# A change to a kernel

A Trainium2 kernel in Tile. Each change is traced through the code before it is run; then its result is given, and at the end why.

## The inputs

From the reference program:

~~~python
D_MODEL = 1024
BATCH = 1
SEQ = 1024
DEPTH = 1
CTX_LEN = 256
GRID_W = 64
D_SSM = D_MODEL
SSM_HEADDIM = 64
SSM_HEADS = D_SSM // SSM_HEADDIM
SSM_GROUPS = 2
D_STATE = 128
D_CONV = 5
CHUNK = 128
D_POOL = D_MODEL
POOL_WINDOWS = (2, 4, 8, 16)
POOL_GROUP = D_POOL // len(POOL_WINDOWS)
D_MIX = D_SSM + D_POOL
D_XBC = D_SSM + 2 * SSM_GROUPS * D_STATE
D_IN_PROJ = D_SSM + D_XBC + 2 * SSM_HEADS + D_POOL
D_FF = 4 * D_MODEL
EPS = 1e-6
IN_SPLITS = (D_SSM, D_SSM + D_XBC, D_SSM + D_XBC + 2 * SSM_HEADS)
kernel_name = "hybrid_ssd_pool_dit_block"
_first_inputs = setup_inputs
_narrow_inputs = setup_inputs
~~~

The reference program's inputs, by name, type and shape:

~~~text
x: float32 [1, 1024, 1024]
c: float32 [1, 1024]
ctx: float32 [1, 256, 1024]
c_ctx: float32 [1024]
w_ada: float32 [1, 1024, 6144]
b_ada: float32 [1, 6144]
pre_mix_g: float32 [1, 1024]
post_mix_g: float32 [1, 1024]
pre_mlp_g: float32 [1, 1024]
post_mlp_g: float32 [1, 1024]
w_in: float32 [1, 1024, 3616]
conv_w: float32 [1, 5, 1536]
conv_b: float32 [1, 1536]
dt_bias: float32 [1, 2, 16]
a_log: float32 [1, 2, 16]
d_skip: float32 [1, 16]
ssm_norm_w: float32 [1, 1024]
pool_w: float32 [1, 4, 256, 256]
pool_scale: float32 [1, 1024]
w_out: float32 [1, 2048, 1024]
w_mlp1: float32 [1, 1024, 4096]
w_mlp2: float32 [1, 4096, 1024]
~~~

## The kernel

This version passes the check below. Parts that the changes do not touch are left out, as marked.

~~~python
from contextlib import ExitStack
import numpy as np
import concourse.bass as bass
import concourse.tile as tile
from concourse import mybir
F32 = mybir.dt.float32
F32R = mybir.dt.float32r
AF = mybir.ActivationFunctionType
ALU = mybir.AluOpType
PSUM = bass.MemoryType.PSUM
DRAM = bass.MemoryType.DRAM
P = 128
KT = 8
T = 1024
TB = 512
TC = 256
NB = T // TB
NCL = T // P
NCC = TC // P
H = 16
GW = 64
GR = T // GW
EPS = 1e-6
WINDOWS = (2, 4, 8, 16)
_VEC = {}
_NV = 0
for _name, _n in (
    ("cc", 16), ("b_ada", 48), ("pre_mix_g", 8), ("post_mix_g", 8), ("pre_mlp_g", 8),
    ("post_mlp_g", 8), ("conv_w", 60), ("conv_b", 12), ("ssm_w", 8), ("pool_s", 8), ("d_skip", 8),
):
    _VEC[_name] = (_NV, _NV + _n)
    _NV += _n
_MATS = ("ident", "U", "L", "SU", "SL", "ones", "c1024", "c512", "sel")
PX, PB, PC, PZ, PU = 0, 8, 10, 12, 20
# ... lines 35 to 43 stand in the diff
    psy = ctx.enter_context(tc.tile_pool(name="psy", bufs=1, space=PSUM))
    psm = ctx.enter_context(tc.tile_pool(name="psm", bufs=2, space=PSUM))
    poolA = ctx.enter_context(tc.tile_pool(name="poolA", bufs=4))
    wp = ctx.enter_context(tc.tile_pool(name="wp", bufs=2))
    def dense_ps(name):
        return psd.tile([P, TB], F32, tag="d", name=name)
    def pair_ps(name):
        return psm.tile([P, 2, TB], F32, tag="m", name=name)
    def misc_ps(name):
# ... lines 53 to 62 stand in the diff
    sy.dma_start(mats, A["mats"])
    M = {n: mats[:, i, :] for i, n in enumerate(_MATS)}
# ... lines 65 to 73 stand in the diff
        tt(lo[:, :k], raw[:, :k], hi[:, :k].bitcast(F32), ALU.subtract)
        return hi, lo
    W = A["w_in"]
    order = [W[PB], W[PB + 1]] + [W[PX + m] for m in range(8)]
# ... lines 78 to 86 stand in the diff
    for q in range(4):
        if q:
# ... lines 89 to 103 stand in the diff
        fetch(i + 2)
        return loaded[i]
    def mm3(out, w, rhs, k0=0, kn=KT, rk0=0, start=True, stop=True, cols=None):
        whi, wlo = w
        rhi, rlo = rhs
        c = slice(None) if cols is None else cols
        for k in range(kn):
            a, b = whi[:, k0 + k, :], wlo[:, k0 + k, :]
            r, s = rhi[:, rk0 + k, c], rlo[:, rk0 + k, c]
            pe.matmul(out, a, r, start=start and k == 0, stop=False)
            pe.matmul(out, a, s, start=False, stop=False)
            pe.matmul(out, b, r, start=False, stop=stop and k == kn - 1)
    def split(src, hi, lo):
# ... lines 117 to 145 stand in the diff
            tt(q, r, r, ALU.mult)
            stt(q, q, -0.5, v, ALU.mult, ALU.mult)
            stt(r, q, 1.5, r, ALU.add, ALU.mult)
# ... lines 149 to 162 stand in the diff
    hctx = new_pool(esR, "hctx", 1, side="right")
    hc_hi = hctx.tile([P, KT, TC], F32R, name="hc_hi")
    hc_lo = hctx.tile([P, KT, TC], F32R, name="hc_lo")
# ... lines 166 to 172 stand in the diff
    for j in range(4):
        for hf in range(2):
# ... lines 175 to 180 stand in the diff
        sy.dma_start(x_t, A["xT"][b])
        xb.append(x_t)
    wdt = const.tile([P, KT, 32], F32, name="wdt")
# ... lines 184 to 202 stand in the diff
                      start=True, stop=True)
        for half in range(2):
            tt(
                ada1[:, half * 8 + 2 * j : half * 8 + 2 * j + 2, :],
                pt[:, 4 * half : 4 * half + 4].rearrange("p (a b) -> p a b", b=2),
                V("b_ada", half * 8 + 2 * j, 2).unsqueeze(2).broadcast_to([P, 2, 2]),
                ALU.add,
            )
        stt(
            G1[:, 2 * j : 2 * j + 2, :],
            ada1[:, 8 + 2 * j : 8 + 2 * j + 2, :],
            1.0,
            V("pre_mix_g", 2 * j, 2).unsqueeze(2).broadcast_to([P, 2, 2]),
            ALU.add,
            ALU.mult,
# ... lines 218 to 233 stand in the diff
                          h_lo[b][:, k, :], st0)
                if k % 2:
                    yield
    def step(g, n=1):
        for _ in range(n):
            next(g, None)
    esS = ctx.enter_context(ExitStack())
    ssd = new_pool(esS, "ssd", 1)
    w_l = ssd.tile([P, 2, NCL, H], F32, name="w_l")
    et_l = ssd.tile([P, NCL, 2, H], F32, name="et_l")
    LH = ssd.tile([P, KT, 2, P], F32R, name="LH")
    RH = [ssd.tile([P, TB], F32R, name=f"RH{i}") for i in range(2)]
# ... lines 246 to 254 stand in the diff
    rows_d = dram.tile([H, 2, NCL, P], F32, name="rows_d")
# ... lines 256 to 261 stand in the diff
        ps = dense_ps("dt_ps")
        for k in range(KT):
            g = k % 4
            o = ps[32 * g : 32 * g + 32, :n]
            pe.matmul(o, wdt[:, k, :], hl[0][:, k, :].bitcast(F32), start=k < 4, stop=False)
        for k in range(KT):
            g = k % 4
            o = ps[32 * g : 32 * g + 32, :n]
            pe.matmul(o, wdt[:, k, :], hl[1][:, k, :].bitcast(F32), start=False, stop=k >= 4)
        act(out, ps[:, :n], AF.Copy)
    def dt_chain(raws, nch, w_o, et_o, lat, pool):
# ... lines 273 to 279 left out
        for c0 in range(0, nch, 4):
            nc_ = min(4, nch - c0)
            pt = misc_ps("dtT")
            for c in range(nc_):
                pe.transpose(pt[:, c * P : (c + 1) * P], raws[:, (c0 + c) * P : (c0 + c + 1) * P], M["ident"])
            pv = pt[:, : nc_ * P].rearrange("p (c g d h) -> p d g c h", g=4, d=2, h=H)
            for d in range(2):
                o = v[:, d, c0 : c0 + nc_]
                tt(o, pv[:, d, 0], dtb[:, d].unsqueeze(1).broadcast_to([P, nc_, H]), ALU.add)
                for g in range(1, 4):
                    tt(o, pv[:, d, g], o, ALU.add)
        e, s, q, p, dt = new("e"), new("s"), new("q"), new("p"), new("dt")
        act(fl(q), fl(v), AF.Abs)
        act(fl(e), fl(q), AF.Exp, scale=-1.0)
        yield
        ve.tensor_scalar(out=fl(s), in0=fl(e), scalar1=2.0, scalar2=None, op0=ALU.add)
        ve.reciprocal(out=fl(s), in_=fl(s))
        stt(fl(s), fl(e), 2.0, fl(s), ALU.mult, ALU.mult)
        stt(fl(q), fl(s), 0.25, fl(s), ALU.mult, ALU.mult)
        ve.tensor_scalar(out=fl(p), in0=fl(q), scalar1=1.0 / 17.0, scalar2=None, op0=ALU.mult)
# ... lines 300 to 306 left out
        if lat:
            ve.tensor_scalar(out=fl(e), in0=fl(dt), scalar1=1e-37, scalar2=None, op0=ALU.max)
            act(fl(q), fl(e), AF.Ln)
            pa = pair_ps("rows")
# ... lines 311 to 327 left out
            for hh in range(2):
                for d in range(2):
                    g = 2 * hh + d
                    for b in range(NB):
                        src = lh_d[hh::2, d, 4 * b : 4 * b + 4].rearrange("m c l t -> (c l) m t")
                        gp.dma_start(LH[32 * g + 2 : 32 * g + 18, :, b], src)
        pb = misc_ps("suf")
        pe.matmul(pb[:, 0:nn], M["SU"], dA[:, 0], start=True, stop=True)
        pe.matmul(pb[:, nn : 2 * nn], M["SL"], dA[:, 1], start=True, stop=True)
        pe.matmul(pb[:, 2 * nn : 4 * nn], M["ones"], fl(dA), start=True, stop=True)
        act(fl(w_o), pb[:, : 2 * nn], AF.Exp)
        if lat:
            pbt = pb[:, 2 * nn : 4 * nn].rearrange("p (d c h) -> p d c h", d=2, h=H)
            act(et_o[:, :, 0], pbt[:, 0], AF.Exp)
            for c in range(nch):
                act(et_o[:, c, 1], pbt[:, 1, nch - 1 - c], AF.Exp)
        else:
            act(fl(et_o), pb[:, 2 * nn : 4 * nn], AF.Exp)
        tt(fl(w_o), fl(w_o), fl(dt), ALU.mult)
    def conv_taps(pad, n, i, out, center=None):
        w0, _ = _VEC["conv_w"]
        def wc(j):
            return vec[:, w0 + i * 5 + j : w0 + i * 5 + j + 1]
        if center is None:
            ve.tensor_scalar(out=out, in0=pad[:, 2 : 2 + n], scalar1=wc(2), scalar2=V("conv_b", i, 1),
                             op0=ALU.mult, op1=ALU.add)
        for j in (0, 1, 3, 4):
            stt(out, pad[:, j : j + n], wc(j), out, ALU.mult, ALU.add)
    def conv_center(ps, i, out):
        w0, _ = _VEC["conv_w"]
        act(out, ps, AF.Identity, bias=V("conv_b", i, 1), scale=vec[:, w0 + i * 5 + 2 : w0 + i * 5 + 3])
    hc = (hc_hi, hc_lo)
    esC = ctx.enter_context(ExitStack())
    cp = new_pool(esC, "cp", 1)
    padc = cp.tile([P, 10, TC + 4], F32, name="padc")
    ve.memset(padc[:, :, 0:2], 0.0)
    ve.memset(padc[:, :, TC + 2 : TC + 4], 0.0)
    Bc = cp.tile([P, 2, NCC, P], F32, name="Bc")
    xn = x_norm()
    step(xn)
    for i in range(10):
        w = next_piece()
# ... lines 370 to 376 stand in the diff
        pass
    esR.close()
    ssb = new_pool(esS, "ssb", 1, side="right")
    Btok = ssb.tile([P, 2, NCL, P], F32, name="Btok")
    Cf = ssb.tile([P, 2, T], F32, name="Cf")
    CB = ssb.tile([P, 2, NCL, P], F32, name="CB")
    def ctx_work():
        ch = dt_chain(dtr_c, NCC, w_c, et_c, False, cp)
        step(ch)
        fs = {}
        def feat(i):
            f = cp.tile([P, TC], F32, tag="cfeat", name="cfeat", bufs=3)
            conv_taps(padc[:, i], TC, (8, 9, 0, 1, 2, 3, 4, 5, 6, 7)[i], f)
            act(f, f, AF.Silu)
            fs[i] = f
        def flip(i):
            f = fs.pop(i)
            pt = misc_ps("cT")
            for c in range(NCC):
                pe.transpose(pt[:, c * P : (c + 1) * P], f[:, c * P : (c + 1) * P], M["ident"])
            if i < 2:
                act(Bc[:, i].rearrange("p a b -> p (a b)"), pt[:, :TC], AF.Copy)
                return
            m = i - 2
            xt = cp.tile([P, TC], F32, tag="cxt", name="cxt", bufs=2)
            act(xt, pt[:, :TC], AF.Copy)
            xw = cp.tile([P, 2, NCC, P], F32, tag="cxw", name="cxw", bufs=3)
            for d in range(2):
                tt(
                    xw[:, d].rearrange("p c (h q) -> p c h q", h=2),
                    xt.rearrange("p (c h q) -> p c h q", c=NCC, h=2),
                    w_c[:, d, :, 2 * m : 2 * m + 2].unsqueeze(3).broadcast_to([P, NCC, 2, 64]),
                    ALU.mult,
# ... lines 410 to 444 left out
    def dense_blocks(w, evict, order_=(0, 1)):
        for b in order_:
            ps = dense_ps("dn")
            mm3(ps, w, hb[b])
            evict(b, ps)
# ... lines 450 to 467 left out
    for i in range(4):
# ... lines 469 to 471 left out
        def ev(b, ps):
            act(pad[:, 2 + b * TB : 2 + (b + 1) * TB], ps, AF.Copy)
            conv_center(ps, 8 + i, out[:, b * TB : (b + 1) * TB])
# ... lines 475 to 484 left out
    for _ in lat_dt:
        pass
    for _ in cw:
        pass
    def bc_group(g):
        for half in range(2):
            cs_ = slice(half * 4, half * 4 + 4)
            pt = misc_ps("BT")
            for c in range(4):
                cc = half * 4 + c
# ... lines 495 to 497 left out
            for c in range(4):
                cc = half * 4 + c
# ... lines 500 to 507 left out
    xp = new_pool(es1, "xp", 1)
# ... lines 509 to 512 left out
    def xs_tokens(m, f):
        xt = xp2.tile([P, NCL, P], F32, tag="xst", name="xst")
        xw = xp.tile([P, NCL, 2, P], F32, tag="xw", name="xw")
        pt = pair_ps("xT")
        for half in range(2):
            for c in range(4):
                cc = half * 4 + c
                pe.transpose(pt[:, half, c * P : (c + 1) * P], f[:, cc * P : (cc + 1) * P], M["ident"])
            cs_ = slice(half * 4, half * 4 + 4)
# ... lines 522 to 530 left out
    def xs_states(m, xw):
# ... lines 532 to 535 left out
        for j0 in (0, 4):
# ... lines 537 to 542 left out
            for j in js:
                prev_s = S0 if j == 0 else S[:, j - 1]
                tt(
                    S[:, j].rearrange("p d (h q) -> p d h q", h=2),
                    prev_s.rearrange("p d (h q) -> p d h q", h=2),
                    et_l[:, j, :, 2 * m : 2 * m + 2].unsqueeze(3).broadcast_to([P, 2, 2, 64]),
                    ALU.mult,
                )
                tt(S[:, j].rearrange("p d q -> p (d q)"), S[:, j].rearrange("p d q -> p (d q)"),
                   st[:, j - j0], ALU.add)
        return S0, S
    def state_in(S, d, cc):
        j = cc - 1 if d == 0 else NCL - 2 - cc
        return S[0][:, d] if j < 0 else S[1][:, j, d]
    def load_rows(m, b):
        rh = RH[(2 * m + b) % 2]
        bs = slice(4 * b, 4 * b + 4)
        for l in range(2):
            gp.dma_start(rh[l : P : 32, :], rh_d[2 * m : 2 * m + 2, :, l, bs, :].rearrange("h d c t -> (h d) (c t)"))
        E = xp2.tile([P, 2, TB], F32, tag="E", name="E")
        for hh in range(2):
            sy.dma_start(
                E[hh * 64 : (hh + 1) * 64].rearrange("p d (c t) -> p d c t", t=P),
                rows_d[2 * m + hh : 2 * m + hh + 1, :, bs, :].broadcast_to([64, 2, 4, P]),
            )
        return rh, E
    def decays(m, b, rh, D, hh):
        pa = pair_ps("arg")
        for d, mask in ((0, NSL), (1, NSU)):
# ... lines 572 to 578 stand in the diff
        for hh in range(2):
            tt(D[:, hh, 0], D[:, hh, 0],
               CB[:, g, 4 * b : 4 * b + 4].rearrange("p c t -> p (c t)"), ALU.mult)
    def off_out(m, b, S, E):
        g = m // 4
        po = pair_ps("off")
        for c in range(4):
            cc = b * 4 + c
            for d in range(2):
                pe.matmul(po[:, d, c * P : (c + 1) * P], state_in(S, d, cc), Cf[:, g, cc * P : (cc + 1) * P],
                          start=True, stop=True)
        tt(E, po, E, ALU.mult)
        tt(E[:, 0], E[:, 0], E[:, 1], ALU.add)
    def y_out(m, b, D, E, xt, xsf, zs):
        yp = psy.tile([P, TB], F32, tag="y", name="y")
        for c in range(4):
            cc = b * 4 + c
            for hh in range(2):
                sl = slice(hh * 64, hh * 64 + 64)
                pe.matmul(yp[sl, c * P : (c + 1) * P], xt[:, cc, sl], D[:, hh, 0, c * P : (c + 1) * P],
                          start=True, stop=True)
        bs = slice(b * TB, (b + 1) * TB)
        stt(xsf[:, bs], xsf[:, bs], V("d_skip", m, 1), yp, ALU.mult, ALU.add)
# ... lines 602 to 607 stand in the diff
        if pv is not None:
            pf, pzs, pxt, pS = pv
            rh0, E0 = load_rows(q, 0)
            rh1, E1 = load_rows(q, 1)
            D = xp.tile([P, 2, 2, TB], F32, tag="D", name="D")
            act(E0, E0, AF.Exp)
            decays(q, 0, rh0, D, 0)
        if m < 8:
            w = next_piece()
            f = xp2.tile([P, T], F32, tag="xsf", name="xsf")
            def ev(b, ps):
                act(pad[:, 2 + b * TB : 2 + (b + 1) * TB], ps, AF.Copy)
                conv_center(ps, m, f[:, b * TB : (b + 1) * TB])
            dense_blocks(w, ev, (0,))
        if pv is not None:
# ... lines 623 to 628 stand in the diff
        if pv is not None:
            y_out(q, 0, D, E0, pxt, pf, pzs)
            act(pzs[:, TB:], pzs[:, TB:], AF.Silu)
        if m < 8:
            act(f, f, AF.Silu)
            w = next_piece()
            zs = xp2.tile([P, T], F32, tag="zs", name="zs")
            dense_blocks(w, lambda b, ps: act(zs[:, :TB], ps, AF.Silu), (0,))
            xt, xw = xs_tokens(m, f)
        if pv is not None:
            D = xp.tile([P, 2, 2, TB], F32, tag="D", name="D")
            act(E1, E1, AF.Exp)
            decays(q, 1, rh1, D, 0)
            decays(q, 1, rh1, D, 1)
            off_out(q, 1, pS, E1)
            mats_y(q, 1, D)
        if m < 8:
            dense_blocks(w, lambda b, ps: act(zs[:, TB:], ps, AF.Copy), (1,))
        if pv is not None:
            y_out(q, 1, D, E1, pxt, pf, pzs)
        if m < 8:
            S = xs_states(m, xw)
# ... lines 651 to 822 stand in the diff
        ps = dense_ps("m1")
# ... lines 824 to 830 stand in the diff
                 poolB.tile([P, KT, TB], F32R, tag="B", name="hid_lo")) for b in range(NB)]
    hid = new_hid()
    n1 = mix_norm(1)
# ... lines 834 to 841 stand in the diff
        w = next_piece()
        mlp1(w, 1, m, hid, t3)
    esO.close()
    mlp = new_pool(ctx, "mlp", 1)
    acc = [mlp.tile([P, KT, TB], F32, name=f"acc{b}") for b in range(NB)]
    def accumulate(ps, b, m, cols, first):
        if first:
            act(acc[b][:, m, cols], ps, AF.Copy)
        else:
            tt(acc[b][:, m, cols], acc[b][:, m, cols], ps, ALU.add)
    full = slice(0, TB)
    for q in range(4):
        if q:
            hid = new_hid()
            for m in range(8):
                w = next_piece()
                for b in range(NB):
                    mlp1(w, b, m, hid, mlp)
        if q == 3:
            break
        for m in range(8):
            w = next_piece()
            for b in range(NB):
                ps = dense_ps("m2")
                mm3(ps, w, hid[b])
                accumulate(ps, b, m, full, q == 0)
    wq = []
    for half in range(2):
        wq.append((poolA.tile([P, 4, KT, P], F32R, tag="A", name="wq_hi"),
# ... lines 871 to 898 stand in the diff
    step(parts[0])
    step(parts[2])
    step(parts[1])
    step(parts[2])
def _pieces(w):
    k, n = w.shape
    return np.ascontiguousarray(w.reshape(k // P, P, n // P, P).transpose(2, 1, 0, 3))
def _cols(v):
    return np.ascontiguousarray(v.reshape(-1, P).T)
def _layout(x, c, ctx, c_ctx, w_ada, b_ada, pre_mix_g, post_mix_g, pre_mlp_g, post_mlp_g, w_in,
            conv_w, conv_b, dt_bias, a_log, d_skip, ssm_norm_w, pool_w, pool_scale, w_out, w_mlp1,
            w_mlp2):
    f = np.float32
    a = {}
    a["xT"] = np.ascontiguousarray(x[0].T.reshape(KT, P, NB, TB).transpose(2, 1, 0, 3))
    a["ctxT"] = np.ascontiguousarray(ctx[0].T.reshape(KT, P, TC).transpose(1, 0, 2))
    vec = [
        np.stack([_cols(c[0]), _cols(c_ctx)], axis=2).reshape(P, 16),
        _cols(b_ada[0]), _cols(pre_mix_g[0]), _cols(post_mix_g[0]), _cols(pre_mlp_g[0]),
        _cols(post_mlp_g[0]),
# ... lines 919 to 924 left out
    mats = {
        "ident": np.eye(P), "U": i[:, None] <= i[None, :], "L": i[:, None] >= i[None, :],
        "SU": i[:, None] > i[None, :], "SL": i[:, None] < i[None, :], "ones": np.ones((P, P)),
        "c1024": np.full((P, P), 1 / (32 * 1024)), "c512": np.full((P, P), 1 / (32 * 512)),
        "sel": (i[:, None] % 32) == i[None, :],
    }
    a["mats"] = np.stack([np.asarray(mats[n], f) for n in _MATS], axis=1)
# ... lines 932 to 946 left out
    for wd in WINDOWS:
# ... lines 948 to 972 left out
~~~

## The check

Each version is built for the chip and then run in the instruction-level simulator with its race detector on. The run must end, and the outputs must be finite and agree with the reference within bounds. A version can fail by a data race, a semaphore race, a deadlock, NaN or inf, wrong values, a read of memory that it has not written, or a refusal by the build. The simulator fills memory that was never written with NaN and refuses most reads of bytes that still belong to an earlier tile. Tile gives a tile its slot at its first write; tiles of one tag take their slots in the order in which the code first writes them, while other ready work may be reordered; a deadlock over slots is found when the kernel is built. The race detector takes semaphore waits and drains, with what follows from them, as order. Queue order serves between TensorE's matmuls and transposes, except in the row-tile case below; on another engine it does not order a compute instruction's write after an earlier compute instruction's read, whatever the distance. It also counts as data races, when nothing orders them, two engines on one PSUM bank and 32-partition quadrant, reads included; two matmuls from different row tiles of one tiling mode into one bank and quadrant; and two Pool instructions in which different Q7 cores both read or both write the same 16 partitions, the cores being counted from each operand's start partition. A wait on an engine's compute instruction covers its earlier compute instructions. Most reads of SBUF or PSUM bytes last written under another tensor's name are refused, padding included.

## Change 1, to the kernel above

~~~diff
--- before.py
+++ after.py
@@ -35,9 +35,15 @@
 def hybrid_block(ctx, tc, A):
     nc = tc.nc
     ve, ac, gp, pe, sy = nc.vector, nc.scalar, nc.gpsimd, nc.tensor, nc.sync
+    class Pool:
+        def __init__(self, stack, name, bufs, width=TB, **kw):
+            kw.setdefault("reuse_waits", "tile")
+            self.pool = stack.enter_context(tc.tile_pool(name=name, bufs=bufs, **kw))
+            self.width = width
+        def tile(self, *a, **kw):
+            return self.pool.tile(*a, **kw)
     def new_pool(stack, name, bufs, **kw):
-        kw.setdefault("reuse_waits", "tile")
-        return stack.enter_context(tc.tile_pool(name=name, bufs=bufs, **kw))
+        return Pool(stack, name, bufs, **kw)
     const = ctx.enter_context(tc.tile_pool(name="const", bufs=1))
     dram = ctx.enter_context(tc.tile_pool(name="dram", bufs=1, space=DRAM))
     psd = ctx.enter_context(tc.tile_pool(name="psd", bufs=3, space=PSUM))
@@ -53,10 +59,15 @@
         return pair_ps(name)[:, 0]
     def stt(out, in0, s, in1, op0, op1):
         ve.scalar_tensor_tensor(out=out, in0=in0, scalar=s, in1=in1, op0=op0, op1=op1)
+    def stt_acc(out, a, b, total):
+        ve.scalar_tensor_tensor(out=out, in0=a, scalar=1.0, in1=b, op0=ALU.mult, op1=ALU.mult,
+                                accum_out=total)
     def tt(out, a, b, op, eng=ve):
         eng.tensor_tensor(out=out, in0=a, in1=b, op=op)
     def act(out, in_, f, bias=0.0, scale=1.0):
-        ac.activation(out=out, in_=in_, func=f, bias=bias, scale=scale)
+        return ac.activation(out=out, in_=in_, func=f, bias=bias, scale=scale)
+    def ln_exp_tables():
+        tc.keep_in_program_order(ac.preload_act_table_set("natural_log_exp_and_others"))
     vec = const.tile([P, _NV], F32, name="vec")
     sy.dma_start(vec, A["vec"])
     mats = const.tile([P, len(_MATS), P], F32, name="mats")
@@ -65,9 +76,11 @@
     def V(name, i=0, n=None):
         a, b = _VEC[name]
         return vec[:, a + i : (b if n is None else a + i + n)]
-    def load_piece(src, k=KT):
+    def load_raw(src, k=KT):
         raw = wp.tile([P, KT, P], F32, tag="raw", name="raw")
         sy.dma_start(raw[:, :k], src)
+        return raw, k
+    def split_raw(raw, k=KT):
         hi = wp.tile([P, KT, P], F32R, tag="whi", name="whi")
         act(hi[:, :k], raw[:, :k], AF.Copy)
         lo = wp.tile([P, KT, P], F32R, tag="wlo", name="wlo")
@@ -78,9 +91,11 @@
     order += [W[PB], W[PB + 1], W[PC], W[PC + 1]]
     for m in range(8):
         order += [W[PX + m], W[PZ + m]]
-    for gi in (3, 2, 1, 0):
-        order += [W[PU + 2 * gi], W[PU + 2 * gi + 1], ("pool", gi)]
-    order += [A["w_out"][1, 0], A["w_out"][1, 1], A["w_out"][0, 0], A["w_out"][0, 1]]
+    for gi in range(3):
+        order += [W[PU + 2 * gi], W[PU + 2 * gi + 1]]
+    order += [A["w_out"][0, 0], A["w_out"][0, 1], W[PU + 6], W[PU + 7]]
+    order += [("pool", gi) for gi in range(4)]
+    order += [A["w_out"][1, 0], A["w_out"][1, 1]]
     for m in (2, 3, 4, 5, 6, 7, 4, 5, 6, 7):
         order += [A["w_out"][1, m], A["w_out"][0, m]]
     order += [A["w_mlp1"][m] for m in range(8)] * 2
@@ -89,15 +104,19 @@
             order += [A["w_mlp1"][q * 8 + m] for m in range(8)]
         if q < 3:
             order += [A["w_mlp2"][q, m] for m in range(8)]
-    loaded = []
+    raws, loaded = [], []
     used = [0]
+    def fetch_raw(upto):
+        while len(raws) < min(upto, len(order)):
+            src = order[len(raws)]
+            if isinstance(src, tuple):
+                raws.append(load_raw(A["pool_w"][src[1]].rearrange("p m k c -> p (m k) c"), 4))
+            else:
+                raws.append(load_raw(src))
     def fetch(upto):
         while len(loaded) < min(upto, len(order)):
-            src = order[len(loaded)]
-            if isinstance(src, tuple):
-                loaded.append(load_piece(A["pool_w"][src[1]].rearrange("p m k c -> p (m k) c"), 4))
-            else:
-                loaded.append(load_piece(src))
+            fetch_raw(len(loaded) + 1)
+            loaded.append(split_raw(*raws[len(loaded)]))
     def next_piece():
         i = used[0]
         used[0] += 1
@@ -117,29 +136,32 @@
         act(hi, src, AF.Copy)
         tt(lo, src, hi.bitcast(F32), ALU.subtract)
     class SumSq:
-        def __init__(self, n, nk, name):
+        def __init__(self, n, nk, name, pool):
             self.pair = pair_ps(name)
             self.ps = self.pair[:, 0]
-            self.n, self.nk, self.k, self.q = n, nk, 0, []
-        def add(self, src, pool):
-            sq = pool.tile([P, TB], F32, tag="sq", name="sq", bufs=4)
-            act(sq[:, : self.n], src, AF.Square)
+            self.n, self.nk, self.k, self.q, self.pool = n, nk, 0, [], pool
+        def tmp(self):
+            return self.pool.tile([P, self.pool.width], F32, tag="sq", name="sq", bufs=4)[:, : self.n]
+        def add(self, src, later=False):
+            sq = self.tmp()
+            act(sq, src, AF.Square)
             self.q.append(sq)
-            if len(self.q) == 4:
-                for g in range(4):
-                    pe.matmul(self.ps[32 * g : 32 * g + 32, : self.n], M["ones"][:, :32],
-                              self.q[g][:, : self.n], start=self.k == 0, stop=self.k + 4 == self.nk)
-                self.q = []
-                self.k += 4
-        def rstd(self, comb, pool):
+            if len(self.q) == 4 and not later:
+                self.round()
+        def round(self):
+            for g in range(4):
+                pe.matmul(self.ps[32 * g : 32 * g + 32, : self.n], M["ones"][:, :32], self.q[g],
+                          start=self.k == 0, stop=self.k + 4 == self.nk)
+            self.q = []
+            self.k += 4
+        def rstd(self, comb):
             n = self.n
-            part = pool.tile([P, TB], F32, tag="sq", name="part", bufs=4)[:, :n]
+            part = self.tmp()
             act(part, self.ps[:, :n], AF.Copy)
             tot = self.pair[:, 1]
             pe.matmul(tot[:, :n], M[comb], part, start=True, stop=True)
-            v = pool.tile([P, TB], F32, tag="sq", name="rs_v", bufs=4)[:, :n]
-            r = pool.tile([P, TB], F32, tag="rs_r", name="rs_r", bufs=1)[:, :n]
-            q = pool.tile([P, TB], F32, tag="sq", name="rs_q", bufs=4)[:, :n]
+            v, q = self.tmp(), self.tmp()
+            r = self.pool.tile([P, self.pool.width], F32, tag="rs_r", name="rs_r", bufs=1)[:, :n]
             ve.tensor_scalar(out=v, in0=tot[:, :n], scalar1=EPS, scalar2=None, op0=ALU.add)
             act(q, v, AF.Ln)
             act(r, q, AF.Exp, scale=-0.5)
@@ -149,14 +171,14 @@
             return r
     def modulated(src, r, G, sh, hi, lo, pool):
         n = src.shape[-1]
-        t = pool.tile([P, TB], F32, tag="modt", name="modt", bufs=2)[:, :n]
+        t = pool.tile([P, pool.width], F32, tag="modt", name="modt", bufs=2)[:, :n]
         stt(t, src, G, r, ALU.mult, ALU.mult)
         act(hi, t, AF.Identity, bias=sh)
         stt(lo, t, sh, hi.bitcast(F32), ALU.add, ALU.subtract)
     ada1 = const.tile([P, 16, 2], F32, name="ada1")
     G1 = const.tile([P, 8, 2], F32, name="G1")
     ada2 = const.tile([P, 32], F32, name="ada2")
-    cs = const.tile([P, 8, 2], F32, name="cs")
+    cs = const.tile([P, 8, 32], F32, name="cs")
     dtb = const.tile([P, 2, H], F32, name="dtb")
     aneg = const.tile([P, 2, H], F32, name="aneg")
     esR = ctx.enter_context(ExitStack())
@@ -166,7 +188,9 @@
     st0 = new_pool(esR, "st0", 1, side="right")
     esW = ctx.enter_context(ExitStack())
     stW = new_pool(esW, "stW", 1, side="right")
-    act(cs.rearrange("p a b -> p (a b)"), V("cc"), AF.Silu)
+    gp.memset(cs, 0.0)
+    act(cs[:, :, 0:2], V("cc").rearrange("p (a b) -> p a b", b=2), AF.Silu)
+    ln_exp_tables()
     xc = stW.tile([P, KT, TC], F32, name="xc")
     sy.dma_start(xc, A["ctxT"])
     wada = []
@@ -175,6 +199,8 @@
             w = stW.tile([P, 4, TB], F32, tag="wada", name="wada", bufs=4)
             sy.dma_start(w, A["w_ada1"][j][:, 4 * hf : 4 * hf + 4])
             wada.append(w)
+        if j == 1:
+            fetch_raw(2)
     xb = []
     for b in range(NB):
         x_t = st0.tile([P, KT, TB], F32, name=f"xb{b}")
@@ -184,19 +210,20 @@
     sy.dma_start(wdt, A["w_dt"])
     sy.dma_start(dtb.rearrange("p a b -> p (a b)"), A["dt_bias"].broadcast_to([P, 32]))
     sy.dma_start(aneg.rearrange("p a b -> p (a b)"), A["a_log"].broadcast_to([P, 32]))
-    ssq = SumSq(TC, KT, "rc")
+    ssq = SumSq(TC, KT, "rc", st0)
     for k in range(KT):
-        ssq.add(xc[:, k, :], st0)
-    rc = ssq.rstd("c1024", st0)
-    row = stW.tile([P, TB], F32, name="row")
-    ve.memset(row, 0.0)
-    for j in range(4):
+        ssq.add(xc[:, k, :])
+    rc = ssq.rstd("c1024")
+    def ada_mm(j):
         ps = dense_ps("adaps")
         for k in range(KT):
             g = k % 4
-            pe.matmul(ps[32 * g : 32 * g + 2, :], cs[:, k, :], wada[2 * j + k // 4][:, k % 4, :], start=k < 4, stop=k >= 4)
-        for g in range(4):
-            act(row[32 * g : 32 * g + 2, :], ps[32 * g : 32 * g + 2, :], AF.Copy)
+            pe.matmul(ps[32 * g : 32 * g + 32, :], cs[:, k, :], wada[2 * j + k // 4][:, k % 4, :],
+                      start=k < 4, stop=k >= 4)
+        row = stW.tile([P, TB], F32, tag="row", name="row", bufs=2)
+        act(row, ps, AF.Copy)
+        return row
+    def ada_cols(j, row):
         pt = misc_ps("adat")
         for i in range(4):
             pe.matmul(pt[:, 2 * i : 2 * i + 2], row[:, i * P : (i + 1) * P], M["sel"][:, :2],
@@ -218,16 +245,27 @@
         )
         for k in (2 * j, 2 * j + 1):
             modulated(xc[:, k, :], rc, G1[:, k, 1:2], ada1[:, k, 1:2], hc_hi[:, k, :], hc_lo[:, k, :], st0)
+    rows_ = []
+    for j in range(4):
+        rows_.append(ada_mm(j))
+        if j:
+            ada_cols(j - 1, rows_[j - 1])
+        if j == 2:
+            fetch(2)
+    ada_cols(3, rows_[3])
     esW.close()
     h_hi = [poolA.tile([P, KT, TB], F32R, tag="A", name=f"h_hi{b}") for b in range(NB)]
     h_lo = [poolA.tile([P, KT, TB], F32R, tag="A", name=f"h_lo{b}") for b in range(NB)]
     hb = [(h_hi[b], h_lo[b]) for b in range(NB)]
     def x_norm():
         for b in range(NB):
-            ssq = SumSq(TB, KT, f"rx{b}")
-            for k in range(KT):
-                ssq.add(xb[b][:, k, :], st0)
-            r = ssq.rstd("c1024", st0)
+            ssq = SumSq(TB, KT, f"rx{b}", st0)
+            for half in range(2):
+                for k in range(4 * half, 4 * half + 4):
+                    ssq.add(xb[b][:, k, :], later=True)
+                yield
+                ssq.round()
+            r = ssq.rstd("c1024")
             yield
             for k in range(KT):
                 modulated(xb[b][:, k, :], r, G1[:, k, 0:1], ada1[:, k, 0:1], h_hi[b][:, k, :],
@@ -246,9 +284,6 @@
     NSL = ssd.tile([P, P], F32R, name="NSL")
     NSU = ssd.tile([P, P], F32R, name="NSU")
     Ir = ssd.tile([P, P], F32R, name="Ir")
-    act(NSL, M["SL"], AF.Copy, scale=-(2.0 ** 100))
-    act(NSU, M["SU"], AF.Copy, scale=-(2.0 ** 100))
-    act(Ir, M["ident"], AF.Copy)
     w_c = ssd.tile([P, 2, NCC, H], F32, name="w_c")
     et_c = ssd.tile([P, 2, NCC, H], F32, name="et_c")
     s0_d = dram.tile([KT, P, 2, P], F32, name="s0_d")
@@ -256,6 +291,9 @@
     rh_d = dram.tile([H, 2, 2, NCL, P], F32, name="rh_d")
     lh_d = dram.tile([H, 2, NCL, 4, P], F32, name="lh_d")
     yg_d = dram.tile([KT, P, T], F32, name="yg_d")
+    act(NSL, M["SL"], AF.Copy, scale=-(2.0 ** 100))
+    act(NSU, M["SU"], AF.Copy, scale=-(2.0 ** 100))
+    act(Ir, M["ident"], AF.Copy)
     act(aneg, aneg, AF.Exp)
     ve.tensor_scalar(out=aneg, in0=aneg, scalar1=-1.0, scalar2=None, op0=ALU.mult)
     def dt_dense(hl, n, out):
@@ -370,7 +408,7 @@
         ps = dense_ps("c_ps")
         mm3(ps[:, :TC], w, hc)
         act(padc[:, i, 2 : TC + 2], ps[:, :TC], AF.Copy)
-        step(xn)
+        step(xn, 2 if i < 6 else 1)
     dtr_c = cp.tile([P, TC], F32, name="dtr_c")
     dt_dense(hc, TC, dtr_c)
     for _ in xn:
@@ -572,7 +610,7 @@
             g = 32 * (2 * hh + d)
             pe.matmul(pa[:, d], mask, Ir.unsqueeze(1).broadcast_to([P, 4, P]), start=True, stop=False)
             pe.matmul(pa[:, d], LH[g : g + 18, m, b], rh[g : g + 18, :], start=False, stop=True)
-        act(D[:, hh], pa, AF.Exp)
+        return act(D[:, hh], pa, AF.Exp)
     def mats_y(m, b, D):
         g = m // 4
         tt(D[:, :, 0], D[:, :, 0], D[:, :, 1], ALU.add)
@@ -602,6 +640,13 @@
         tt(xsf[:, bs], xsf[:, bs], E[:, 0], ALU.add)
         tt(zs[:, bs], zs[:, bs], xsf[:, bs], ALU.mult)
         sy.dma_start(yg_d[m][:, bs], zs[:, bs])
+    crow = xp.tile([P, 1024], F32, name="crow")
+    sy.dma_start(crow, A["c_row"].broadcast_to([P, 1024]))
+    act(crow, crow, AF.Silu)
+    def ada_rest(i):
+        wt = xp.tile([P, 1024], F32, tag="wa2", name="wa2")
+        sy.dma_start(wt, A["w_ada2"][i])
+        stt_acc(wt, wt, crow, ada2[:, i : i + 1])
     pv = None
     for m in range(9):
         q = m - 1
@@ -623,6 +668,8 @@
             decays(q, 0, rh0, D, 1)
             off_out(q, 0, pS, E0)
             mats_y(q, 0, D)
+            for i in range(4 * q, 4 * q + 4):
+                ada_rest(i)
         if m < 8:
             dense_blocks(w, ev, (1,))
             conv_taps(pad, T, m, f, True)
@@ -651,172 +698,206 @@
             pv = (f, zs, xt, S)
     es1.close()
     esS.close()
+    ln_exp_tables()
+    Gm = const.tile([P, 8], F32, name="Gm")
+    G2 = const.tile([P, 8], F32, name="G2")
+    Gf = const.tile([P, 8], F32, name="Gf")
+    sh2 = ada2[:, 8:16]
+    tt(ada2, ada2, V("b_ada", 16, 32), ALU.add)
+    tt(Gm, ada2[:, 0:8], V("post_mix_g"), ALU.mult)
+    stt(G2, ada2[:, 16:24], 1.0, V("pre_mlp_g"), ALU.add, ALU.mult)
+    tt(Gf, ada2[:, 24:32], V("post_mlp_g"), ALU.mult)
     poolB = new_pool(ctx, "poolB", 4)
-    pm = [(poolB.tile([P, KT, TB], F32R, tag="B", name=f"pm_hi{b}"),
-           poolB.tile([P, KT, TB], F32R, tag="B", name=f"pm_lo{b}")) for b in range(NB)]
+    yn = [(poolB.tile([P, KT, TB], F32R, tag="B", name=f"yn_hi{b}"),
+           poolB.tile([P, KT, TB], F32R, tag="B", name=f"yn_lo{b}")) for b in range(NB)]
+    d_d = dram.tile([KT, P, T], F32, name="d_d")
     esU = ctx.enter_context(ExitStack())
     up = new_pool(esU, "up", 1)
+    esY = ctx.enter_context(ExitStack())
+    yp_ = new_pool(esY, "ypool", 1, side="right", width=256)
     WM = WINDOWS[-1]
-    pending = None
-    def pool_mm(gi, w, dvs):
+    BOX = GR * GW
+    def y_norm():
         for b in range(NB):
-            bs = slice(b * 8, (b + 1) * 8)
-            dh = up.tile([P, 2, TB], F32R, tag="dh", name="dh")
-            dl = up.tile([P, 2, TB], F32R, tag="dl", name="dl")
-            for k in range(2):
-                split(dvs[k][:, bs, :].rearrange("p a b -> p (a b)"), dh[:, k], dl[:, k])
-            for mm in range(2):
-                m = gi * 2 + mm
-                ps = dense_ps("pw")
-                mm3(ps, w, (dh, dl), k0=mm * 2, kn=2)
-                act(pm[b][0][:, m], ps, AF.Copy, scale=V("pool_s", m, 1))
-                stt(pm[b][1][:, m], ps, V("pool_s", m, 1), pm[b][0][:, m].bitcast(F32), ALU.mult,
-                    ALU.subtract)
-    for gi in (3, 2, 1, 0):
+            for g in range(2):
+                for hf in range(2):
+                    c0 = b * TB + hf * 256
+                    yts = []
+                    ssq = SumSq(256, 4, "ry", yp_)
+                    for k in range(4):
+                        yt = yp_.tile([P, 256], F32, tag="yt", name="yt", bufs=4)
+                        sy.dma_start(yt, yg_d[4 * g + k, :, c0 : c0 + 256])
+                        ssq.add(yt, later=True)
+                        yts.append(yt)
+                    yield
+                    ssq.round()
+                    r = ssq.rstd("c512")
+                    for k in range(4):
+                        t = yp_.tile([P, 256], F32, tag="ytmp", name="ytmp", bufs=2)
+                        stt(t, yts[k], V("ssm_w", 4 * g + k, 1), r, ALU.mult, ALU.mult)
+                        cs_ = slice(hf * 256, hf * 256 + 256)
+                        split(t, yn[b][0][:, 4 * g + k, cs_], yn[b][1][:, 4 * g + k, cs_])
+                    yield
+    def box_tile(name, l):
+        return up.tile([P, BOX], F32, tag=("ra", "rb")[l % 2], name=name)
+    def box_input(gi, w):
+        wd = WINDOWS[gi]
+        h2 = wd // 2
+        nc0 = GW + wd - 1
+        cu_t = up.tile([P, GR * (GW + WM - 1)], F32, tag="cu", name="cu", bufs=2)
+        cu = cu_t[:, : GR * nc0].rearrange("p (a b) -> p a b", b=nc0)
+        gp.memset(cu[:, :, 0:h2], 0.0)
+        if h2 > 1:
+            gp.memset(cu[:, :, h2 + GW :], 0.0)
+        def ev(b, ps):
+            act(cu[:, b * 8 : (b + 1) * 8, h2 : h2 + GW], ps.rearrange("p (a b) -> p a b", b=GW), AF.Copy)
+        dense_blocks(w, ev)
+        return cu
+    def box_diff(gi, m, cu, ic):
         wd = WINDOWS[gi]
         h2 = wd // 2
         lev = wd.bit_length() - 1
-        nr0, nc0 = GR + wd - 1, GW + wd - 1
+        nh = 1 if wd == 2 else 2
+        ru_t = up.tile([P, (GR + WM - 1) * GW], F32, tag="ru", name="ru")
+        ru = ru_t[:, : (GR + wd - 1) * GW].rearrange("p (a b) -> p a b", b=GW)
+        gp.memset(ru[:, 0:h2, :], 0.0)
+        if h2 > 1:
+            gp.memset(ru[:, h2 + GR :, :], 0.0)
+        nr = GR // nh
+        for hf in range(nh):
+            src, n = cu[:, hf * nr : (hf + 1) * nr, :], GW + wd - 1
+            for l in range(lev):
+                s_ = 1 << l
+                n -= s_
+                if l == lev - 1:
+                    dst = ru[:, h2 + hf * nr : h2 + (hf + 1) * nr, :]
+                else:
+                    dst = box_tile("bc", l)[:, : nr * n].rearrange("p (a b) -> p a b", b=n)
+                tt(dst, src[:, :, 0:n], src[:, :, s_ : s_ + n], ALU.add)
+                src = dst
+        dv = up.tile([P, GR, GW], F32, tag="dv", name="dv")
+        ncl = GW // nh
+        for hf in range(nh):
+            cs_ = slice(hf * ncl, (hf + 1) * ncl)
+            src, n = ru[:, :, cs_], GR + wd - 1
+            for l in range(lev):
+                s_ = 1 << l
+                n -= s_
+                dst = box_tile("br", l)[:, : n * ncl].rearrange("p (a b) -> p a b", b=ncl)
+                tt(dst, src[:, 0:n, :], src[:, s_ : s_ + n, :], ALU.add)
+                src = dst
+            tt(dv[:, :, cs_], src, ic[:, :, cs_], ALU.mult)
+        tt(dv, dv, cu[:, :, h2 : h2 + GW], ALU.subtract)
+        sy.dma_start(d_d[m], dv.rearrange("p a b -> p (a b)"))
+    yn_steps = y_norm()
+    part = {}
+    for gi in range(4):
         ic = up.tile([P, GR, GW], F32, tag="ic", name="ic")
         sy.dma_start(ic.rearrange("p a b -> p (a b)"), A["icnt"][gi : gi + 1, :].broadcast_to([P, T]))
-        dvs = []
+        if gi == 3:
+            for _ in yn_steps:
+                pass
+            for m in range(2):
+                w = next_piece()
+                for b in range(NB):
+                    if m == 0:
+                        if b == 0:
+                            held = pair_ps("mixq")
+                        part[m, b] = held[:, b]
+                    elif b == 0:
+                        part[m, b] = psy.tile([P, TB], F32, tag="y", name="mixy")
+                    else:
+                        part[m, b] = dense_ps("mixp")
+                    mm3(part[m, b], w, yn[b], stop=False)
         for mm in range(2):
             m = gi * 2 + mm
-            if mm == 0:
-                ru_t = up.tile([P, (GR + WM - 1) * GW], F32, tag="ru", name="ru")
-                ru = ru_t[:, : nr0 * GW].rearrange("p (a b) -> p a b", b=GW)
-                gp.memset(ru[:, 0:h2, :], 0.0)
-                if h2 > 1:
-                    gp.memset(ru[:, h2 + GR :, :], 0.0)
-                cu_t = up.tile([P, GR * (GW + WM - 1)], F32, tag="cu", name="cu")
-                cu = cu_t[:, : GR * nc0].rearrange("p (a b) -> p a b", b=nc0)
-                gp.memset(cu, 0.0)
-            w = next_piece()
-            def ev(b, ps):
-                act(ru[:, h2 + b * 8 : h2 + (b + 1) * 8, :], ps.rearrange("p (a b) -> p a b", b=GW), AF.Copy)
-            dense_blocks(w, ev)
-            if pending is not None and mm == 0:
-                pool_mm(*pending)
-                pending = None
-            src, nr = ru, nr0
-            for l in range(lev):
-                s_ = 1 << l
-                nr -= s_
-                if l == lev - 1:
-                    dst = cu[:, :, h2 : h2 + GW]
-                else:
-                    t_ = up.tile([P, (GR + WM - 2) * GW], F32, tag=("ra", "rb")[l % 2], name="box")
-                    dst = t_[:, : nr * GW].rearrange("p (a b) -> p a b", b=GW)
-                tt(dst, src[:, 0:nr, :], src[:, s_ : s_ + nr, :], ALU.add)
-                src = dst
-            src, ncl = cu, nc0
-            for l in range(lev):
-                s_ = 1 << l
-                ncl -= s_
-                t_ = up.tile([P, (GR + WM - 2) * GW], F32, tag=("ra", "rb")[l % 2], name="box")
-                dst = t_[:, : GR * ncl].rearrange("p (a b) -> p a b", b=ncl)
-                tt(dst, src[:, :, 0:ncl], src[:, :, s_ : s_ + ncl], ALU.add)
-                src = dst
-            dv = up.tile([P, GR, GW], F32, tag="dv", name="dv", bufs=2)
-            tt(dv, src, ic, ALU.mult)
-            tt(dv, dv, ru[:, h2 : h2 + GR, :], ALU.subtract)
-            dvs.append(dv)
-        pending = (gi, next_piece(), dvs)
-    pool_mm(*pending)
+            cu = box_input(gi, next_piece())
+            box_diff(gi, m, cu, ic)
+            if gi < 3:
+                step(yn_steps, 3)
+    esY.close()
+    pm = [(poolA.tile([P, KT, TB], F32R, tag="A", name=f"pm_hi{b}"),
+           poolA.tile([P, KT, TB], F32R, tag="A", name=f"pm_lo{b}")) for b in range(NB)]
+    esD = ctx.enter_context(ExitStack())
+    dp = new_pool(esD, "dp", 1, side="right")
+    for gi in range(4):
+        w = next_piece()
+        for b in range(NB):
+            dr = dp.tile([P, 2, TB], F32, tag="dr", name="dr")
+            sy.dma_start(dr, d_d[2 * gi : 2 * gi + 2, :, b * TB : (b + 1) * TB].rearrange("k p t -> p k t"))
+            dh = dp.tile([P, 2, TB], F32R, tag="dh", name="dh")
+            dl = dp.tile([P, 2, TB], F32R, tag="dl", name="dl")
+            split(dr, dh, dl)
+            ps = pair_ps("pw")
+            for mm in range(2):
+                m = gi * 2 + mm
+                mm3(ps[:, mm], w, (dh, dl), k0=mm * 2, kn=2)
+                act(pm[b][0][:, m], ps[:, mm], AF.Copy, scale=V("pool_s", m, 1))
+                stt(pm[b][1][:, m], ps[:, mm], V("pool_s", m, 1), pm[b][0][:, m].bitcast(F32), ALU.mult,
+                    ALU.subtract)
+    esD.close()
     esU.close()
     esO = ctx.enter_context(ExitStack())
     mp = new_pool(esO, "mp", 1)
     t3 = new_pool(esO, "t3", 1)
     mix = [mp.tile([P, KT, TB], F32, name=f"mix{b}") for b in range(NB)]
     x1_d = dram.tile([NB, P, KT, TB], F32, name="x1_d")
-    yn = [(poolA.tile([P, KT, TB], F32R, tag="A", name=f"yn_hi{b}"),
-           poolA.tile([P, KT, TB], F32R, tag="A", name=f"yn_lo{b}")) for b in range(NB)]
+    mix_sq = {}
     def mix_out(m, b, ps):
         act(mix[b][:, m], ps, AF.Copy)
-    part = {}
     for m in range(2):
         w = next_piece()
         for b in range(NB):
-            part[m, b] = dense_ps("mixp") if (m, b) != (1, 1) else psy.tile([P, TB], F32, tag="y", name="mixq")
-            mm3(part[m, b], w, pm[b], stop=False)
-    def y_norm(g, b):
-        yt = mix[b][:, 4 * g : 4 * g + 4]
-        sy.dma_start(yt, yg_d[4 * g : 4 * g + 4, :, b * TB : (b + 1) * TB].rearrange("k p t -> p k t"))
-        ssq = SumSq(TB, 4, "ry")
-        for k in range(4):
-            ssq.add(yt[:, k], t3)
-        r = ssq.rstd("c512", t3)
-        for k in range(4):
-            tmp = t3.tile([P, TB], F32, tag="modt", name="ytmp", bufs=2)
-            stt(tmp, yt[:, k], V("ssm_w", 4 * g + k, 1), r, ALU.mult, ALU.mult)
-            split(tmp, yn[b][0][:, 4 * g + k], yn[b][1][:, 4 * g + k])
-    for b in range(NB):
-        for g in range(2):
-            y_norm(g, b)
-    for m in range(2):
-        w = next_piece()
-        for b in range(NB):
-            mm3(part[m, b], w, yn[b], start=False)
+            mm3(part[m, b], w, pm[b], start=False)
             mix_out(m, b, part[m, b])
-    crow = mix[1][:, 6:8].rearrange("p a b -> p (a b)")
-    sy.dma_start(crow, A["c_row"].broadcast_to([P, 1024]))
-    act(crow, crow, AF.Silu)
-    Gm = const.tile([P, 8], F32, name="Gm")
-    G2 = const.tile([P, 8], F32, name="G2")
-    Gf = const.tile([P, 8], F32, name="Gf")
-    sh2 = ada2[:, 8:16]
-    def ada_rest(i0, i1):
-        for i in range(i0, i1):
-            wt = wp.tile([P, KT, P], F32, tag="raw", name="wa2").rearrange("p a b -> p (a b)")
-            sy.dma_start(wt, A["w_ada2"][i])
-            ve.scalar_tensor_tensor(out=wt, in0=wt, scalar=1.0, in1=crow, op0=ALU.mult, op1=ALU.mult,
-                                    accum_out=ada2[:, i : i + 1])
     hm = [None, None]
     def mix_norm(b):
-        ssq = SumSq(TB, KT, "mms")
+        ssq = SumSq(TB, KT, "mms", t3)
         for k in range(KT):
-            ssq.add(mix[b][:, k], t3)
-        r = ssq.rstd("c1024", t3)
+            ssq.add(mix[b][:, k])
+        r = ssq.rstd("c1024")
         yield
-        ssq = SumSq(TB, KT, "xms")
-        for k in range(KT):
-            xr = t3.tile([P, TB], F32, tag="modt", name="xr", bufs=2)
-            sy.dma_start(xr, A["xT"][b][:, k])
-            stt(mix[b][:, k], mix[b][:, k], Gm[:, k : k + 1], r, ALU.mult, ALU.mult)
-            tt(mix[b][:, k], mix[b][:, k], xr, ALU.add)
-            ssq.add(mix[b][:, k], t3)
+        ssq = SumSq(TB, KT, "xms", t3)
+        for half in range(2):
+            for k in range(4 * half, 4 * half + 4):
+                xr = t3.tile([P, TB], F32, tag="modt", name="xr", bufs=2)
+                sy.dma_start(xr, A["xT"][b][:, k])
+                stt(mix[b][:, k], mix[b][:, k], Gm[:, k : k + 1], r, ALU.mult, ALU.mult)
+                tt(mix[b][:, k], mix[b][:, k], xr, ALU.add)
+                ssq.add(mix[b][:, k], later=True)
+            yield
+            ssq.round()
         sy.dma_start(x1_d[b], mix[b])
-        r = ssq.rstd("c1024", t3)
+        r = ssq.rstd("c1024")
         yield
         hh = poolA.tile([P, KT, TB], F32R, tag="A", name="hm_hi")
         hl = poolA.tile([P, KT, TB], F32R, tag="A", name="hm_lo")
+        hm[b] = (hh, hl)
         for k in range(KT):
             modulated(mix[b][:, k], r, G2[:, k : k + 1], sh2[:, k : k + 1], hh[:, k], hl[:, k], t3)
-        hm[b] = (hh, hl)
-    def out_unit(m, blocks):
+            if k == 3:
+                yield
+    def out_unit(m, blocks, after=None):
         w = next_piece()
         pss = []
         for b in blocks:
             pss.append(dense_ps("mixp"))
             mm3(pss[-1], w, pm[b], stop=False)
+        if after:
+            step(after)
         w = next_piece()
         for b, ps in zip(blocks, pss):
             mm3(ps, w, yn[b], start=False)
             mix_out(m, b, ps)
-    for i, m in enumerate((2, 3)):
-        ada_rest(8 * i, 8 * i + 8)
+        if after:
+            step(after)
+    for m in (2, 3):
         out_unit(m, (0, 1))
-    for i, m in enumerate((4, 5, 6, 7)):
-        ada_rest(16 + 4 * i, 20 + 4 * i)
+    for m in (4, 5, 6, 7):
         out_unit(m, (0,))
-    tt(ada2, ada2, V("b_ada", 16, 32), ALU.add)
-    tt(Gm, ada2[:, 0:8], V("post_mix_g"), ALU.mult)
-    stt(G2, ada2[:, 16:24], 1.0, V("pre_mlp_g"), ALU.add, ALU.mult)
-    tt(Gf, ada2[:, 24:32], V("post_mlp_g"), ALU.mult)
     n0 = mix_norm(0)
     for m in (4, 5, 6, 7):
-        out_unit(m, (1,))
-        step(n0)
+        out_unit(m, (1,), n0)
     for _ in n0:
         pass
     def mlp1(w, b, m, hid, pool):
@@ -824,7 +905,7 @@
         mm3(ps, w, hm[b])
         r = pool.tile([P, TB], F32, tag="modt", name="relu", bufs=2)
         act(r, ps, AF.Relu)
-        tt(r, r, r, ALU.mult)
+        act(r, r, AF.Square)
         split(r, hid[b][0][:, m], hid[b][1][:, m])
     def new_hid():
         return [(poolB.tile([P, KT, TB], F32R, tag="B", name="hid_hi"),
@@ -834,8 +915,7 @@
     for m in range(8):
         w = next_piece()
         mlp1(w, 0, m, hid, t3)
-        if m in (0, 3, 5):
-            step(n1)
+        step(n1)
     for _ in n1:
         pass
     for m in range(8):
@@ -871,28 +951,28 @@
                    poolA.tile([P, 4, KT, P], F32R, tag="A", name="wq_lo")))
     def final(b, cols):
         n = cols.stop - cols.start
-        ssq = SumSq(n, KT, "fms")
-        for half in range(2):
-            for m in range(half * 4, half * 4 + 4):
-                wh, wl = wq[half]
-                if b == 0:
-                    raw = wp.tile([P, KT, P], F32, tag="raw", name="raw")
-                    sy.dma_start(raw, A["w_mlp2"][3, m])
-                    act(wh[:, m % 4], raw, AF.Copy)
-                    tt(wl[:, m % 4], raw, wh[:, m % 4].bitcast(F32), ALU.subtract)
-                ps = dense_ps("m2")
-                mm3(ps[:, :n], (wh[:, m % 4], wl[:, m % 4]), hid[b], cols=cols)
-                accumulate(ps[:, :n], b, m, cols, False)
-                ssq.add(acc[b][:, m, cols], mlp)
+        ssq = SumSq(n, KT, "fms", mlp)
+        for m in range(KT):
+            wh, wl = wq[m // 4]
+            if b == 0:
+                raw, _ = load_raw(A["w_mlp2"][3, m])
+                act(wh[:, m % 4], raw, AF.Copy)
+                tt(wl[:, m % 4], raw, wh[:, m % 4].bitcast(F32), ALU.subtract)
+            ps = dense_ps("m2")
+            mm3(ps[:, :n], (wh[:, m % 4], wl[:, m % 4]), hid[b], cols=cols)
+            accumulate(ps[:, :n], b, m, cols, False)
+            ssq.add(acc[b][:, m, cols])
+            act(acc[b][:, m, cols], acc[b][:, m, cols], AF.Copy, scale=Gf[:, m : m + 1])
         yield
-        r = ssq.rstd("c1024", mlp)
-        for k in range(KT):
-            xr = mlp.tile([P, TB], F32, tag="modt", name="x1r", bufs=2)
-            sy.dma_start(xr[:, :n], x1_d[b][:, k, cols])
-            stt(acc[b][:, k, cols], acc[b][:, k, cols], Gf[:, k : k + 1], r, ALU.mult, ALU.mult)
-            tt(acc[b][:, k, cols], acc[b][:, k, cols], xr[:, :n], ALU.add)
-            if k % 4 == 3:
-                sy.dma_start(A["out"][b][:, k - 3 : k + 1, cols], acc[b][:, k - 3 : k + 1, cols])
+        r = ssq.rstd("c1024")
+        for h0 in (0, 4):
+            ks = slice(h0, h0 + 4)
+            for k in range(h0, h0 + 4):
+                xr = mlp.tile([P, TB], F32, tag="modt", name="x1r", bufs=2)
+                sy.dma_start(xr[:, :n], x1_d[b][:, k, cols])
+                tt(acc[b][:, k, cols], acc[b][:, k, cols], r, ALU.mult)
+                tt(acc[b][:, k, cols], acc[b][:, k, cols], xr[:, :n], ALU.add)
+            sy.dma_start(A["out"][b][:, ks, cols], acc[b][:, ks, cols])
     parts = [final(0, full), final(1, slice(0, 256)), final(1, slice(256, 512))]
     step(parts[0])
     step(parts[1])
~~~

### Trace

1. Hunks in order.
- `Pool` wraps `tile_pool` and carries `width`.
- `stt_acc`, a returning `act`, and `ln_exp_tables`.
- `load_piece` is split into `load_raw`/`split_raw` (tags raw, whi, wlo).
- Piece `order` is rearranged for the pool and w_out pieces.
- `SumSq` owns its pool and gains `later`/`round`.
- `cs` grows to [P,8,32]; `ada_mm`/`ada_cols` are pipelined over `row` with 2 bufs.
- `x_norm` has more yields.
- NSL, NSU and Ir move.
- `crow` and `wa2` enter xp; `ada_rest` runs in the mixer.
- `yn` moves to poolB, `pm` to poolA, and the box filter goes columns first through `d_d`.
- `part` starts with yn, in `pair_ps`, psy and one dense bank.
- `mix_norm`, `out_unit`, `mlp1` and `final` are retimed.

2. Pool wrapper. Is every pool given to `SumSq` or `modulated` one with a `width`? st0, yp_, t3 and mlp all come from `new_pool`. `const`, `poolA` and `wp` are raw pools but are never passed there. Closed.

3. Pieces. The order runs PU0..PU5, w_out[0,0], w_out[0,1], PU6, PU7, four pool pieces, w_out[1,0], w_out[1,1]. The code takes two PU pieces for gi 0, 1 and 2. At gi 3 it takes two for `mm3(part[m, b], w, yn[b], stop=False)`, then PU6 and PU7, then four in the `pw` loop, then two with `pm`. Later `out_unit` uses w_out[1,m] with pm and w_out[0,m] with yn, so w_out[0] is the yn half in both places. The sequences match.

4. Early fetch. `fetch_raw(2)` fills both raw slots and `fetch(2)` splits both. At piece 0, `fetch(i + 2)` finds two loaded. At piece 1 it reuses the whi slot of piece 0, whose matmuls are already in the code. A pool piece writes only `[:, :4]`, and `mm3` with k0 = 0 or 2, kn = 2 reads indices 0 to 3.

5. ada. Who writes `cs[:, :, 2:32]`? `gp.memset(cs, 0.0)` does, and Silu then writes 0:2, which Tile orders as an overlap. Each matmul writes 32 rows of quadrant g, with `start=k < 4` opening each quadrant once, so all 128 rows of `ps` are written before `act(row, ps, AF.Copy)`. K is 128, so these are column tiles rather than row tiles. `sel` sums rows j, 32+j, 64+j and 96+j as before. Row slots: mm0, mm1, cols0, mm2 (slot 0), cols1, mm3 (slot 1), cols2, cols3; every reuse follows its reader in the code.

6. wada has four slots for eight tiles, and the fifth DMA precedes the first reader in the code. Can it lock? The first four feed ada_mm(0) and ada_mm(1), which need only `cs`. The ACT table preload comes after the `cs` activation, and no ACT work before it needs wada. The raw loads stand ahead of the fifth wada DMA. No cycle.

7. `SumSq`. Four `sq` tiles, then `round`; then four more, `part`, `v`, `q` in four slots. In `x_norm` the queue holds exactly four at each yield, and `round` follows before the next four. Each block yields 2+1+4 = 7 times, 14 in all; the steps number 1+12+4 = 17, and a drain loop follows. The PSUM pair is first written in `round`, and only dense banks are used between.

8. Mixer. `ada_rest(i)` runs for q = 0..7, i = 4q..4q+3, so columns 0..31 of ada2 are all written before `tt(ada2, ada2, V("b_ada", 16, 32), ALU.add)`. wa2 has one slot; the DMA waits for the previous in-place multiply by the tile release. crow and wa2 add 8 KiB to xp; its declarations are partly left out (lines 509 to 512, 532 to 535), so that total cannot be formed.

9. Box filter. wd=16: cu is [16,79]. Each half of 8 rows goes to 78, 76, 72, 64 columns; the largest scratch is 8·78 = 624, against 1024. Row stage, 32 columns: 30·32 = 960. wd=2: 16·64 = 1024. All fit `BOX`. Is all padding written? In cu, h2 left columns and h2−1 right ones: 8+64+7 = 79. In ru, 8+16+7 = 31 rows. For wd=2 there are no right pads: 1+64 = 65 and 1+16 = 17. Offsets agree with the old centring, and `cu[:, :, h2 : h2 + GW]` is the unfiltered input. ra and rb alternate, each rewritten after its reader.

10. Space there. Old up: ra and rb 15360, ru 7936, cu 5056, dh and dl 8192, ic 4096, dv 8192: 48832 bytes. New up: 8192+10112+7936+4096+4096 = 34432; yp_ is 4096+1024+4096+2048 = 11264. Together 45696, plus 960 more for cs: 46656, below the old figure. After `esY.close()`, dp adds 12288 to up: 46720, plus 960 is 47680, still below. In absolute terms: poolA and poolB 131072, wp 24576, printed const tiles about 8096, and 45696 give 209440 of about 212800.

11. `y_norm` makes 8 rounds of 2 yields, 16; the steps are 6·3 = 18, then a drain. All of yg_d is written in the mixer, and d_d is fully written (m = 0..7) before `dr` reads it. yn is complete before its first matmul.

12. PSUM at gi 3. `held` takes one pair, psy its single bank, part[1,1] one of three dense banks. box_input then has two dense banks and `pw` the other pair. Each held group has its own bank, so another group's start flag cannot clear its written-bits; the Trainium skill says such a clear covers the output's whole bank on the written quadrants. Continuation with `start=False` therefore accumulates onto the yn part. No lock.

13. Slots of tag A: pm follows h, whose last readers are PU7's matmuls, already issued. hm[0] needs two slots, freed once `out_unit(7, (0,))` has read pm[0]; n0 starts afterwards. hm[1] takes pm[1]'s. Tag B: hid[0] takes yn[0]'s. n0 and n1 are both drained before their hm is read. mix[0] has m = 0..7 before n0.

14. `final`: the square is taken before the in-place Gf scale, then r and x1 are applied. Algebra unchanged. `act(r, r, AF.Square)` equals the old product.

15. Weighing: no trip produced a missing writer, an unordered pair or a full ring. The riskiest new access is the long-held open groups in `part`, closed by their separate banks and by `mm3(part[m, b], w, pm[b], start=False)`. What remains uncertain is the unseen xp total and the table-preload call. The forecast is a pass.

Verdict before the run: it passes the check (chance of passing: 82 in 100).

### Result

The version passed the check.

## Why change 1 passed

A near version deadlocked:

~~~text
DeadlockException: Deadlock detected!
Tile ru_4988 (needed by I-4989, InstMemset from kernel.py::763) is waiting for a slot of tag 'ru' (without tag= or offset=, a tile's tag is its name) of pool 'up' (bufs=1); all of that tag's slots are held by ru_4889.
Tile dn_4837 (needed by I-4838, InstMatmult from kernel.py::132) is waiting for a slot of tag 'd' of pool 'psd' (bufs=3); all of that tag's slots are held by mixp_4722, mixp_4747, mixp_4778.
Tile whi_4929 (needed by I-4930, InstActivation from kernel.py::68) is waiting for a slot of tag 'whi' (without tag= or offset=, a tile's tag is its name) of pool 'wp' (bufs=2); all of that tag's slots are held by whi_4774, whi_4830.
[cut]
~~~

From that version to this one:

~~~diff
--- before.py
+++ after.py
@@ -801,6 +801,10 @@
                 w = next_piece()
                 for b in range(NB):
-                    if (m, b) == (1, 1):
-                        part[m, b] = psy.tile([P, TB], F32, tag="y", name="mixq")
+                    if m == 0:
+                        if b == 0:
+                            held = pair_ps("mixq")
+                        part[m, b] = held[:, b]
+                    elif b == 0:
+                        part[m, b] = psy.tile([P, TB], F32, tag="y", name="mixy")
                     else:
                         part[m, b] = dense_ps("mixp")
~~~

The easiest place to break is the four open groups in `part` at gi 3. Each starts with `mm3(part[m, b], w, yn[b], stop=False)` and keeps its bank until the `pm` matmuls, which come after both remaining box pieces.

Those pieces go through `dense_blocks`, which needs a slot of tag "d" in `psd` (bufs=3). In the near version only (1, 1) used psy, so (0, 0), (0, 1) and (1, 0) took all three dense slots. The message shows this: `dn_4837` waits, and the slots are held by `mixp_4722`, `mixp_4747`, `mixp_4778`. The cycle is that `dn` feeds the box filter, which feeds `d_d`, then `pm`, and only the `pm` matmuls and `mix_out` release `mixp`. The `ru` and `whi` waits are likely downstream of it.

Here `held = pair_ps("mixq")` takes both m = 0 blocks, psy takes (1, 0), and only (1, 1) is dense. Two "d" slots stay free for `dn`, and one of the two "m" pairs for `pw`; the y_norm pairs are finished by the drain before `held` is first written. The slot counts come from the code; that tiles of a tag share its bufs slots and a full ring can deadlock the build comes from the message.

On a chip. No chip run of this version is shown, and a pass in the simulator leaves that open.

The trace in hindsight. The forecast was right. Step 12 decided it: it counted one pair, psy and one of three dense banks held, left two for `box_input` and the other pair for `pw`. The near run confirms that this was the live risk, though the step closed with a bare "No lock" and did not spell out the cycle through `d_d` and `pm`.

Step 7 is loose: the queue in `x_norm` holds four only at the two yields that precede `round`, and is empty at the other five of each block. The recounted sums hold: 48832, 34432, 45696, 46720 and 209440 bytes; 14 yields against 17 steps; 16 against 18.

Step 8 left the xp total open because lines are omitted, and step 15 left the table preload open; the pass settles both for the build and the simulator.

To carry over. When a change opens PSUM accumulation groups early and closes them after other work, count the slots of each tag they hold, and check that the work in between, on which their closing depends, still has a slot of every tag it needs.
